# A change to a kernel

A Trainium2 kernel in Tile. Each change is traced through the code before it is run; then its result is given, and at the end why.

## The inputs

From the reference program:

~~~python
D_MODEL = 1024
BATCH = 1
SEQ = 512
DEPTH = 1
D_MIX = D_MODEL
MLA_HEADS = 4
MLA_NOPE = 128
MLA_ROPE = 64
MLA_QK = MLA_NOPE + MLA_ROPE
MLA_V = 128
MLA_Q_LORA = 384
MLA_KV_LORA = 256
DIFF_HEADS = 4
DIFF_DQK = 64
DIFF_DV = 2 * DIFF_DQK
IN_MLA = MLA_Q_LORA + MLA_KV_LORA + MLA_ROPE
IN_DIFF_Q = DIFF_HEADS * 2 * DIFF_DQK
IN_DIFF_V = DIFF_HEADS * DIFF_DV
IN_COLS = IN_MLA + 2 * IN_DIFF_Q + IN_DIFF_V
ROPE_THETA = 10000.0
Q_BLOCK = 128
RMS_EPS = 1e-6
PEER_HEADS = 8
PEER_NKEYS = 128
PEER_EXPERTS = PEER_NKEYS * PEER_NKEYS
PEER_DK_HALF = 128
PEER_TOPK = 16
PEER_CHUNK = 128
ADA_INIT = 0.2
DEPTH_2 = 2
N_A_LAYERS = DEPTH_2 // 2
N_B_LAYERS = DEPTH_2 - N_A_LAYERS
EPS = 1e-6
EXPAND = 2
CONV_D = EXPAND * D_MODEL
CONV_WIDTH = 3
N_HEADS = 16
HEAD_DIM = D_MODEL // N_HEADS
N_KV_GROUPS = 4
HEADS_PER_GROUP = N_HEADS // N_KV_GROUPS
ATTN_D = N_HEADS * HEAD_DIM
KV_D = N_KV_GROUPS * HEAD_DIM
N_BRANCH = 3
N_KV_STREAMS = 6
ROT_DIM = HEAD_DIM // 4
CMP_BLOCK = 32
def setup_inputs(seed=0):
    out = dict(first_inputs(seed))
    for name, value in second_inputs(seed + 1).items():
        if name != "x":
            out[name + "_2"] = value
    return out
def setup_inputs(seed=0):
    import zlib
    import numpy as np
    out = dict(_drawn_inputs(seed))
    spreads = {}
    factors = {'norm1_g': 8.0,
     'mla_q_lat_g': 8.0,
     'mla_w_q_up': 3.76,
     'mla_kv_lat_g': 8.0,
     'mla_q_g': 8.0,
     'mla_k_g': 8.0,
     'diff_q_g': 8.0,
     'diff_k_g': 8.0,
     'diff_lq1': 62.761,
     'diff_lk1': 6.235,
     'diff_lq2': 5.731,
     'diff_lk2': 2.947,
     'diff_subln_g': 8.0,
     'norm2_g': 8.0,
     'a_norm_2': 5.342,
     'kv_norm_2': 64.0,
     'cmp_pos_k_2': 58.207,
     'cmp_pos_v_2': 30.624,
     'b_norm_2': 64.0,
     'final_norm_2': 29.814}
    for name, (base, spread) in spreads.items():
        noise = np.random.default_rng([zlib.crc32(name.encode()), seed]).standard_normal(out[name].shape)
        drawn = base * np.exp(spread * noise) if base else spread * noise
        out[name] = __import__('jax').numpy.asarray(drawn.astype(out[name].dtype))
    for name, factor in factors.items():
        out[name] = (out[name] * factor).astype(out[name].dtype)
    return out
~~~

## The kernel

This version passes the check below. Parts that the changes do not touch are left out, as marked.

~~~python
import math
from contextlib import ExitStack
import numpy as np
import concourse.bass as bass
import concourse.tile as tile
from concourse import mybir
from concourse._compat import with_exitstack
F32 = mybir.dt.float32
F32R = mybir.dt.float32r
BF = mybir.dt.bfloat16
I32 = mybir.dt.int32
U32 = mybir.dt.uint32
AF = mybir.ActivationFunctionType
OP = mybir.AluOpType
AX = mybir.AxisListType
PSUM = bass.MemoryType.PSUM
DRAM = bass.MemoryType.DRAM
P = 128
S = 512
NT = S // P
D = 1024
KD = D // P
EPS = 1e-6
# ... lines 24 to 29 stand in the diff
GU = 1.6
VB = 8
NGA = 2
A4 = 1.2
NR = ()
QB = (3, 0, 2, 1)
SB = 4
PB = 2
OB = 2
TR = ()
A5 = 1.2
# ... lines 41 to 50 left out
ALL = slice(0, S)
HALVES = (slice(0, HALF), slice(HALF, S))
class Ctx:
    LOAD_AHEAD = 2
    SPLIT_AHEAD = 1
    def __init__(self, tc, a):
# ... lines 57 to 59 left out
        self.raw, self.hl = {}, {}
        self.bg, self.bg2 = [], []
        self.vpool = None
        self.rate2 = 0
        self.norm = self.behind = None
        self.credit = self.credit2 = 0
    def add_unit(self, key, srcs, n, split=True, shape=None):
        self.pos[key] = len(self.units)
        self.units.append((key, srcs, n, split))
    def _load(self, i):
        key, src, n, split = self.units[i]
        if self.vpool is not None and key[0] == "V":
# ... lines 72 to 75 left out
        if len(src.shape) == 3:
            view = view.rearrange("p (a b) -> p a b", a=src.shape[1])
        self.nc.sync.dma_start(view, src)
        self.raw[i] = t
    def _split(self, i):
        key, src, n, split = self.units[i]
        if not split:
            return
        r = self.raw.pop(i)
        hi = self.wpool.tile([P, 1024], F32R, name="whi", bufs=self.SPLIT_AHEAD + 2)
        lo = self.wpool.tile([P, 1024], F32R, name="wlo", bufs=self.SPLIT_AHEAD + 2)
        self.nc.scalar.activation(hi[:, :n], r[:, :n], AF.Copy)
        self.last = self.nc.vector.tensor_tensor(lo[:, :n], r[:, :n], hi[:, :n].bitcast(F32), op=OP.subtract)
        if self.behind is not None:
# ... lines 90 to 110 left out
    def later(self, gen):
        self.bg.append(gen)
# ... lines 113 to 129 left out
    def drain2(self):
        while self.bg2:
            self.credit2 = self._work(self.bg2, 1.0)
# ... lines 133 to 137 left out
    def drain_to(self, n):
        while len(self.bg) > n:
            self.credit = self._work(self.bg, 1.0)
    def drain(self):
        while self.bg:
            self.credit = self._work(self.bg, 1.0)
# ... lines 144 to 155 left out
    def gemm_halves(self, jobs, act, done=None, after=None):
        jobs = [(o, [(self.get(key), k0) for key, k0 in us]) for o, us in jobs]
# ... lines 158 to 168 left out
    def gemm_t(self, keys, outs, act, N, pump=3.0):
# ... lines 170 to 178 left out
    def halves(self, hi, lo, src, eng=None):
        self.nc.scalar.activation(hi, src, AF.Copy)
        self.nc.vector.tensor_tensor(lo, src, hi.bitcast(F32), op=OP.subtract)
    def rstd(self, ssq, n, out):
        self.nc.scalar.activation(out, ssq, AF.Sqrt, bias=self.eps, scale=1.0 / n)
        self.nc.vector.reciprocal(out, out)
class Modulation:
# ... lines 186 to 198 left out
    def later(self, j, room, ps):
        c, nc, acc = self.c, self.c.nc, room()
        for k in range(KD):
            w = c.wpool.tile([P, 1024], F32, name="wraw", bufs=c.LOAD_AHEAD + 2)
            nc.sync.dma_start(w, c.a["ada_w"][k * P:(k + 1) * P, j * D:(j + 1) * D])
            yield 0.0
            self.add(acc, w, k)
            yield 1.2
        for b in range(KD):
            nc.tensor.matmul(ps[:, b:b + 1], acc[:, b * P:(b + 1) * P], c.ones[:, 0:1], start=True, stop=True)
        o = slice(8 * j, 8 * j + 8)
        nc.vector.tensor_tensor(self.mod[:, o], ps, self.b[:, o], op=OP.add)
        yield 0.1
def bcast(ap, n):
    return bass.AP(tensor=ap.tensor, offset=ap.offset, ap=[[0, n]] + list(ap.ap))
def load_consts(c, ctx):
# ... lines 215 to 222 left out
    c.identb = cp.tile([P, P], BF, name="identb")
    nc.vector.tensor_copy(c.identb, c.ident)
    c.maskb = cp.tile([P, P], BF, name="maskb")
    nc.gpsimd.memset(c.maskb, 0.0)
    nc.gpsimd.affine_select(c.maskb, c.maskb, pattern=[[-1, P]], compare_op=OP.is_ge, fill=NEG,
                            base=0, channel_multiplier=1)
class Norm:
    def __init__(self, c, psp, x, ps="ps", bufs=None):
        self.c, self.x = c, x
        self.bank = lambda: psp.tile([P, S], F32, name=ps, bufs=bufs)
        self.scope = ExitStack()
        c.ctx.push(self.scope)
        self.pool = self.scope.enter_context(c.tc.tile_pool(name="norm", bufs=1, side="right"))
        self.acc = self.pool.tile([P, S], F32, name="acc")
        self.r = self.pool.tile([P, S], F32, name="r")
        self.rows = slice(0, P)
        root = self.pool.tile([P, 1], F32, name="root")
        c.nc.scalar.activation(root, c.eps, AF.Sqrt)
    def square(self, k, ts, first=False):
        nc = self.c.nc
        for t in range(ts.start, ts.stop, HALF):
            a, x = self.acc[:, t:t + HALF], self.x[:, k, t:t + HALF]
            if first:
                nc.scalar.activation(a, x, AF.Square)
            else:
                sq = self.pool.tile([P, HALF], F32, name="sq", bufs=2)
                nc.scalar.activation(sq, x, AF.Square)
                nc.vector.tensor_tensor(a, a, sq, op=OP.add)
    def finish(self, ts):
        nc, pool = self.c.nc, self.pool
        for t in range(ts.start, ts.stop, HALF):
# ... lines 254 to 259 left out
            nc.scalar.activation(y, pb[:, HALF:HALF + n], AF.Sqrt, bias=self.c.eps, scale=1.0 / D)
            nc.vector.tensor_scalar(v, pb[:, HALF:HALF + n], 1.0 / D, EPS, op0=OP.mult, op1=OP.add)
            nc.vector.reciprocal(y, y)
# ... lines 263 to 266 left out
            nc.vector.tensor_tensor(d, self.c.ident[:, None, :].to_broadcast([P, n, P]),
                                    y[:, :, None].to_broadcast([P, n, P]), op=OP.mult)
            nc.tensor.matmul(pb[:, :HALF], self.c.ones, d.rearrange("p t n -> p (t n)"), start=True, stop=True)
            nc.scalar.activation(self.r[:, t:t + HALF], pb[:, :HALF], AF.Copy)
        return self
    def whole(self):
        nc, row = self.c.nc, self.bank()
        for k in range(KD):
            sq = self.pool.tile([P, S], F32, name="sqs", bufs=2)
            nc.scalar.activation(sq, self.x[:, k, :], AF.Square)
            nc.tensor.matmul(row[0:1, :], self.c.ones[:, 0:1], sq, start=k == 0, stop=k == KD - 1)
        self.rows = slice(0, 1)
        nc.scalar.activation(self.acc[0:1, :], row[0:1, :], AF.Copy)
        return self.finish(ALL)
    def scale(self, k, ts, g, sh, act):
        c, nc = self.c, self.c.nc
        t1 = self.pool.tile([P, S], F32, name="nt", bufs=2)[:, :ts.stop - ts.start]
        nc.vector.scalar_tensor_tensor(t1, self.x[:, k, ts], g[:, k:k + 1], self.r[:, ts], op0=OP.mult, op1=OP.mult)
        hi, lo = act[0][:, k, ts], act[1][:, k, ts]
        if sh is None:
            c.halves(hi, lo, t1)
        else:
            nc.scalar.activation(hi, t1, AF.Identity, bias=sh[:, k:k + 1])
            c.last = nc.vector.scalar_tensor_tensor(lo, t1, sh[:, k:k + 1], hi.bitcast(F32), op0=OP.add, op1=OP.subtract)
    def apply(self, g, sh, act):
# ... lines 292 to 307 stand in the diff
        for s in range(len(stages) - 1, -1, -1):
            j = step - s
            if 0 <= j < n:
                st[j] = stages[s](j, st.get(j))
        if bg:
# ... lines 313 to 320 stand in the diff
        g1n = pool.tile([P, KD], F32, name="g1n")
        nc.gpsimd.dma_start(g1n, a["norm1_g"])
        modps = psm.tile([P, 48], F32, name="modps")
        act = (pool.tile([P, KD, S], F32R, name="act_hi"), pool.tile([P, KD, S], F32R, name="act_lo"))
        norm = Norm(c, psp, xres).whole()
        first = pool.tile([P, NT, S], F32, name="vM").rearrange("p (h j) n -> p h j n", h=2)
        two = [pool.tile([P, NT, 768], F32, name="raw", bufs=2).rearrange("p t n -> p (t n)") for _ in range(2)]
        ring = [t[:, i * D:(i + 1) * D] for i in range(3) for t in two]
        for n in ("qT", "kT"):
            t = pool.tile([P, 4, S], F32, name=n).rearrange("p t n -> p (t n)")
            ring += [t[:, :D], t[:, D:]]
        ge = pool.tile([P, KD], F32, name="ge")
        both = lambda t: t[:, 0:2 * KD].rearrange("p (j b) -> p j b", j=2)
        for hf in range(2):
            for k in range(KD):
                w = ring[(hf * KD + k) % len(ring)].rearrange("p (j n) -> p j n", j=2)
                src = a["ada_w"][k * P:(k + 1) * P, 0:2 * D].rearrange("p (j n) -> p j n", j=2)
                ada_dma = nc.sync.dma_start(w, src[:, :, hf * S:(hf + 1) * S])
                op = ada.add(first[:, hf], w, k)
                if hf == 0 and k == SP0:
                    c.behind = op
                if hf == 1 and k == SP1:
                    c.in_turn(op, c.last)
            for k in range(4 * hf, 4 * hf + 4):
                if k % 2 == 0:
                    for b in (k, k + 1):
                        for j in range(2):
                            nc.tensor.matmul(modps[:, j * KD + b:j * KD + b + 1],
                                             first[:, hf, j, (b % 4) * P:(b % 4 + 1) * P], c.ones[:, 0:1], start=True,
                                             stop=True)
                    two_ = slice(k, k + 2)
                    nc.vector.tensor_tensor(both(mod)[:, :, two_], both(modps)[:, :, two_], both(ada.b)[:, :, two_],
# ... lines 353 to 355 left out
                if hf and k == 4:
                    c.behind = op
                norm.scale(k, ALL, ge, mod, act)
            if hf == 0:
                last = c.last
                c.ahead(("w_in", 2, 0))
# ... lines 362 to 374 left out
        g_mq = gload("mla_q_g", 192)
# ... lines 376 to 381 left out
        scope.close()
        norm.scope.close()
        pool1 = scope.enter_context(tc.tile_pool(name="pa1", bufs=1))
        SC_M, SC_D = 192.0 ** -0.5, 64.0 ** -0.5
        table(nc.vector.tensor_scalar(g_mq, g_mq, SC_M, None, op0=OP.mult))
        table(nc.vector.tensor_scalar(g_dq, g_dq, SC_D, None, op0=OP.mult))
        table(nc.vector.tensor_scalar(g_sub, g_sub, 1.0 - LAMBDA_INIT, None, op0=OP.mult))
        table(nc.vector.tensor_tensor(g_mq[:, :128], g_mq[:, :128], g_mk[:, :128], op=OP.mult))
        def rope_tab(name, g):
            t = pool.tile([P, 2, NT, 64], F32, name="rt_" + name)
            for hf in range(2):
                o = slice(hf * 32, hf * 32 + 32)
                q = slice(32 - hf * 32, 64 - hf * 32)
                gb = g[:, None, o].to_broadcast([P, NT, 32])
                go = g[:, None, q].to_broadcast([P, NT, 32])
                table(nc.vector.tensor_tensor(t[:, 0, :, o], rope[:, :, 0:32], gb, op=OP.mult))
                if hf == 0:
# ... lines 399 to 403 left out
        rt_mq = rope_tab("mq", g_mq[:, 128:192])
        rt_mk = rope_tab("mk", g_mk[:, 128:192])
        rt_dq = rope_tab("dq", g_dq)
        rt_dk = rope_tab("dk", g_dk)
        def rotate(dsts, x, tab, tb, G):
            t1 = pool.tile([P, S], F32, name="rot1", bufs=1)
            t2 = pool.tile([P, S], F32, name="rot2", bufs=1)
            out, tmp = [t[:, :G * 64].rearrange("p (g d) -> p g d", g=G) for t in (t1, t2)]
            cosb = tab[:, 0, tb, None, :].to_broadcast([P, G, 64])
            nc.vector.tensor_tensor(out, x, cosb, op=OP.mult)
            for hf in range(2):
                o = slice(hf * 32, hf * 32 + 32)
                q = slice(32 - hf * 32, 64 - hf * 32)
                nc.vector.tensor_tensor(tmp[:, :, o], x[:, :, q],
                                        tab[:, 1, tb, None, o].to_broadcast([P, G, 32]), op=OP.mult)
            for dst in dsts:
                nc.vector.tensor_tensor(dst, out, tmp, op=OP.add)
        def vt(name, keys, N, act_in):
            outs = [psp.tile([P, S], F32, name="ps") for _ in range(NT)]
            c.gemm_t(keys, [o[:, :N] for o in outs], act_in, N)
            return outs
        def evac(dst, outs, N):
            for tb in range(NT):
                if tb in EV:
# ... lines 428 to 437 stand in the diff
                put(b0, n, pt)
        latT = {}
        def lat(name, raw, N, g, nb):
            ssq = pool.tile([P, NT], F32, name="ssq" + name)
            junk = pool.tile([P, 768], F32, name="nsq", bufs=2)
            for tb in range(NT):
                nc.scalar.activation(junk[:, :N], raw[:, tb, :N], AF.Square, accum_out=ssq[:, tb:tb + 1])
            yield 1.5
            rs = pool.tile([P, NT], F32, name="rs" + name)
            c.rstd(ssq, N, rs)
            yield 1.5
            hi = pool1.tile([P, nb, S], F32R, name=name + "T_hi")
            lo = pool1.tile([P, nb, S], F32R, name=name + "T_lo")
            latT[name] = (hi, lo)
            for tb in range(NT):
                nc.vector.scalar_tensor_tensor(raw[:, tb, :N], raw[:, tb, :N], rs[:, tb:tb + 1], g,
                                               op0=OP.mult, op1=OP.mult)
                if tb % 2:
                    yield 1.5
            def src(i):
                b, tb = divmod(i, NT)
                return raw[:, tb, b * P:(b + 1) * P]
            def put(b0, n, pt):
                c.halves(hi[:, b0 // NT, :], lo[:, b0 // NT, :], pt)
            for b in range(nb):
                transposes(lambda i: src(b * NT + i), NT, lambda b0, n, pt: put(b * NT, n, pt))
                yield 1.5
        dT = {}
        qkT = {}
        def heads64(raw, ssq, rs, G, n0=0):
            junk = pool.tile([P, 768], F32, name="nsq", bufs=2)
            for tb in range(NT):
                nc.scalar.activation(junk[:, :G * 64], raw[:, tb, n0:n0 + G * 64], AF.Square)
                nc.vector.tensor_reduce(ssq[:, tb, :], junk[:, :G * 64].rearrange("p (g d) -> p g d", g=G),
                                        axis=AX.X, op=OP.add)
                if tb % 2:
                    yield 1.5
            c.rstd(ssq.rearrange("p a b -> p (a b)"), 64, rs.rearrange("p a b -> p (a b)"))
        def rot_heads(raw, rs, G, tab, n0=0, dst=None):
            for tb in range(NT):
                xv = raw[:, tb, n0:n0 + G * 64].rearrange("p (g d) -> p g d", g=G)
                nc.vector.tensor_tensor(xv, xv, rs[:, tb, :, None].to_broadcast([P, G, 64]), op=OP.mult)
                rotate([xv] if dst is None else dst(tb), xv, tab, tb, G)
                yield 1.5
        def diff_qk(name, raw, tab):
            ssq = pool.tile([P, NT, 8], F32, name="ssqd", bufs=2)
            rs = pool.tile([P, NT, 8], F32, name="rsd", bufs=2)
            yield from heads64(raw, ssq, rs, 8)
            yield 1.5
            dst = pool.tile([P, 4, S], F32, name="qT" if name == "dq" else "kT")
            dT[name] = dst
            yield from rot_heads(raw, rs, 8, tab)
            for h in range(4):
                transposes(lambda i: raw[:, i, h * P:(h + 1) * P], NT,
# ... lines 492 to 497 stand in the diff
        outs = project(2, 512)
        c.behind = None
        evac(raw_dq[:, :, :512], outs, 512)
        for j in (2, 3, 4):
            c.later2(ada.later(j, lambda: pool.tile([P, D], F32, name="adacc", bufs=1), modps[:, 16 + 8 * (j - 2):24 + 8 * (j - 2)]))
        c.rate2 = A4
        c.later(diff_qk("dq", raw_dq, rt_dq))
        raw_dk = pool.tile([P, NT, 768], F32, name="raw", bufs=2)
        outs = project(3, 512)
        evac(raw_dk[:, :, :512], outs, 512)
        c.later(diff_qk("dk", raw_dk, rt_dk))
        outs = project(0, 384)
        c.drain_to(1)
        raw_q = pool.tile([P, NT, 768], F32, name="raw", bufs=2)
        evac(raw_q[:, :, :384], outs, 384)
        c.later(lat("q", raw_q, 384, gq_lat, 3))
        raw_kv = pool1.tile([P, NT, 320], F32, name="rawkv")
        outs = project(1, 320)
        evac(raw_kv, outs, 320)
        c.later(lat("kv", raw_kv, 256, gkv_lat, 2))
        kpeT = pool.tile([P, S], F32, name="kpeT")
        def kpe():
            ssq = pool.tile([P, NT, 1], F32, name="ssqp")
            rs = pool.tile([P, NT, 1], F32, name="rsp")
            yield from heads64(raw_kv, ssq, rs, 1, 256)
            yield 1.5
            kp2 = pool1.tile([P, NT, 2, 64], F32, name="kp2")
            yield from rot_heads(raw_kv, rs, 1, rt_mk, 256, lambda tb: [kp2[:, tb, i:i + 1, :] for i in range(2)])
            transposes(lambda i: kp2[:, i, :, :].rearrange("p a b -> p (a b)"), NT,
# ... lines 527 to 548 stand in the diff
        dump("vm", vm)
        lam = pool.tile([P, 4], F32, name="lam")
        junk = pool.tile([P, 64], F32, name="lj")
        for i in range(2):
            nc.vector.scalar_tensor_tensor(junk, lqk[:, 2 * i, :], 1.0, lqk[:, 2 * i + 1, :], op0=OP.mult,
                                           op1=OP.mult, accum_out=lam[:, i:i + 1])
# ... lines 555 to 637 stand in the diff
        c.drain()
        dump("od", od)
        qT = pool.tile([P, 4, S], F32, name="qT")
        kT = pool.tile([P, 4, S], F32, name="kT")
        for h in range(4):
            transposes(lambda i: raw_mq[:, i, h * 192:h * 192 + 128], NT,
                       lambda b0, n, pt: nc.scalar.activation(qT[:, h, :], pt, AF.Copy))
# ... lines 645 to 650 stand in the diff
        dump("mqT", qT)
        dump("mkT", kT)
        dump("kpeT", kpeT)
# ... lines 654 to 660 stand in the diff
            nc.tensor.matmul(s_[:, qb * P:n], c.identb, c.maskb, start=False, stop=True)
# ... lines 662 to 678 stand in the diff
        for h in range(4):
            for qb in range(NT):
                nc.vector.scalar_tensor_tensor(od[:, qb, h, :], od[:, qb, h, :], rso[:, qb * 4 + h:qb * 4 + h + 1],
                                               g_sub, op0=OP.mult, op1=OP.mult)
            transposes(lambda i: od[:, i, h, :], NT,
# ... lines 684 to 689 stand in the diff
                                           op1=OP.add)
            norm.square(m, ts, m == 0)
        outs = {}
        for m in range(KD):
            outs[m] = psp.tile([P, S], F32, name="ps")
            if m >= KD - 2:
                continue
            c.gemm_w(("w_out", m), outs[m], mixed)
            add(m, outs[m], ALL)
            c.pump2(A2)
        c.gemm_halves([(outs[m], [(("w_out", m), 0)]) for m in (6, 7)], mixed, lambda j, o, ts: add(6 + j, o, ts), norm.finish)
        c.drain2()
        c.rate2 = 0
        dump("x1", xres)
def units_a(c):
# ... lines 705 to 720 stand in the diff
NCAND = 50
LOWEST = -3.0e38
def phase_peer(c, xres, xscope, mod, dump):
    tc, nc, a = c.tc, c.nc, c.a
    stack = ExitStack()
    dram = stack.enter_context(tc.tile_pool(name="spill", bufs=1, space=DRAM))
    NC_ = ND // 32
    Gd = dram.tile([NC_, P, P * 32], F32, name="Gd")
    Ad = [dram.tile([P, 4 * ND], F32, name=f"Ad{g}") for g in range(32)]
    xd = dram.tile([P, KD, S], F32, name="xd")
    nc.gpsimd.dma_start(xd, xres)
    gpool = stack.enter_context(tc.tile_pool(name="pg", bufs=1))
    with tc.tile_pool(name="pe", bufs=1) as pool, ExitStack() as psc, \
            ExitStack() as vscope, ExitStack() as sscope, ExitStack() as rscope:
        psp = psc.enter_context(tc.tile_pool(name="pse", bufs=1, space=PSUM))
# ... lines 736 to 745 left out
        with tc.tile_pool(name="pe0", bufs=1) as pool0:
# ... lines 747 to 750 left out
            first = [psp.tile([P, S], F32, name="mm", bufs=3) for _ in range(2)]
            c.gemm_halves([(o, [(("peer_q", hp), 0)]) for hp, o in enumerate(first)], act)
            for hf in range(2):
                pt = psp.tile([P, S], F32, name="tp", bufs=1)
                for k in range(4):
                    kk = 4 * hf + k
# ... lines 757 to 759 left out
                    nc.tensor.transpose(pt[:, k * P:(k + 1) * P], hs, c.ident)
                nc.scalar.activation(hG[:, hf * S:(hf + 1) * S], pt, AF.Copy)
        norm.scope.close()
        xscope.close()
        dump("h2", act)
        pool = spool = sscope.enter_context(tc.tile_pool(name="pe1", bufs=1))
        rpool = rscope.enter_context(tc.tile_pool(name="pr", bufs=1, side="right"))
# ... lines 767 to 771 left out
        def top16(vals, idx, src, width, tmp):
            nc.vector.max(vals[:, 0:8], src)
            nc.vector.max_index(idx[:, 0:8], vals[:, 0:8], src)
            nc.vector.match_replace(tmp, vals[:, 0:8], src, LOWEST)
            nc.vector.max(vals[:, 8:16], tmp)
            nc.vector.max_index(idx[:, 8:16], vals[:, 8:16], tmp)
        def keys16(hp, s_):
# ... lines 779 to 782 left out
        def select(tb):
# ... lines 784 to 818 left out
            sm = pool.tile([P, 8], F32, name="gss", bufs=1)
# ... lines 820 to 848 left out
            pt = psp.tile([P, S], F32, name="tp", bufs=1)
# ... lines 850 to 887 left out
        def gather():
# ... lines 889 to 893 left out
            for h in range(8):
                sl = slice(16 * h, 16 * h + 16)
                for j in range(16 * h, 16 * h + 16):
                    u = rows(a["peer_u_rows"], j, "ug", 3)
                    junk = gpool.tile([P, D], BF, name="gjunk", bufs=1)
                    c.in_turn(nc.vector.scalar_tensor_tensor(junk, u, 1.0, hG, op0=OP.mult, op1=OP.mult,
                                                             accum_out=aG[:, j:j + 1]))
# ... lines 901 to 911 left out
        def scores(hp):
            def f(qT):
# ... lines 914 to 917 left out
                s_ = pool.tile([P, S], F32, name="s_", bufs=2)
# ... lines 919 to 937 left out
        for tb in (3, 0, 1, 2):
# ... lines 939 to 942 left out
        for grp in range(32):
            ga = gpool.tile([P, 4, ND], F32, name="ga", bufs=NGA)
            for j in range(4):
                if not sel_left and vpool is None:
                    sscope.close()
                    vpool = vscope.enter_context(tc.tile_pool(name="pv", bufs=1))
# ... lines 949 to 956 left out
        c.drain()
        if vpool is None:
            sscope.close()
            vpool = vscope.enter_context(tc.tile_pool(name="pv", bufs=1))
        rscope.close()
        psc.close()
        psp = psc.enter_context(tc.tile_pool(name="psv", bufs=1, space=PSUM))
# ... lines 964 to 990 left out
        with tc.tile_pool(name="pvr", bufs=1, side="right") as c.vpool:
            weight(0)
            for i in range(P):
# ... lines 994 to 1004 left out
                else:
                    c.drain2()
# ... lines 1007 to 1018 left out
        def turn(m):
            nc.tensor.transpose(y[m][:, ND:S], yG[:, m * P:(m + 1) * P], c.ident)
            add(m, HALVES[1])
# ... lines 1022 to 1038 left out
def phase_conv(c, xres, dump):
    tc, nc, a = c.tc, c.nc, c.a
    with tc.tile_pool(name="cv", bufs=1) as pool, tc.tile_pool(name="psc", bufs=8, space=PSUM) as psp:
# ... lines 1042 to 1052 left out
            norm.bank = lambda: psp.tile([P, S], F32, name="ps")
# ... lines 1054 to 1059 left out
            o = psp.tile([P, S], F32, name="ps")
# ... lines 1061 to 1067 left out
        pair = [psp.tile([P, S], F32, name="ps") for _ in range(2)]
# ... lines 1069 to 1089 left out
            o = psp.tile([P, S], F32, name="ps")
# ... lines 1091 to 1105 left out
def phase_nsa(c, xres, xscope, out, dump):
    tc, nc, a = c.tc, c.nc, c.a
    SCALE = 64.0 ** -0.5
    with tc.tile_pool(name="ns", bufs=1) as pool, ExitStack() as scope0, ExitStack() as scope:
# ... lines 1110 to 1133 left out
        psp = scope.enter_context(tc.tile_pool(name="psn", bufs=8, space=PSUM))
        p1 = scope.enter_context(tc.tile_pool(name="ns1", bufs=1))
# ... lines 1136 to 1138 left out
            o = psp.tile([P, S], F32, name="ps")
# ... lines 1140 to 1143 left out
        for kv in range(2):
# ... lines 1145 to 1150 left out
        for kv in range(2):
            cS[kv] = p1.tile([P, 4, S], F32, name="cS", bufs=2)
            if kv == 0:
                os = [psp.tile([P, S], F32, name="ps") for _ in range(2)]
# ... lines 1155 to 1164 left out
            sw = psp.tile([P, S], F32, name="ps")
# ... lines 1166 to 1172 left out
        def put_k(br, m, o):
            _, kr = rope_d(o, 1.0)
# ... lines 1175 to 1188 left out
        for kv in range(2):
            w2, pos = small[kv]
            acc = p1.tile([P, 256], F32, name="pacc")
            hps = [psp.tile([P, S], F32, name="ps") for _ in range(2)]
# ... lines 1193 to 1205 left out
            bps = psp.tile([P, S], F32, name="ps")
            for jb in range(2):
                nc.tensor.matmul(bps[:, jb:jb + 1], acc[:, jb * P:(jb + 1) * P], c.ones[:, 0:1], start=True, stop=True)
            bias = p1.tile([P, 2], F32, name="cbias")
# ... lines 1210 to 1217 left out
                kp = psp.tile([P, S], F32, name="ps")
# ... lines 1219 to 1224 left out
                vp = psp.tile([P, S], F32, name="ps")
# ... lines 1226 to 1234 left out
        outs = [psp.tile([P, S], F32, name="ps") for _ in range(NT)]
        c.gemm_t([(("w_kv_v", u), 2 * u, 2) for u in range(4)], outs, act, S)
        put_k(*prev)
        for tb in range(NT):
# ... lines 1239 to 1246 left out
        psp = scope.enter_context(tc.tile_pool(name="psq", bufs=8, space=PSUM))
        qscope = ExitStack()
        Qpool = qscope.enter_context(tc.tile_pool(name="nsq", bufs=1, side="right"))
# ... lines 1250 to 1252 left out
        p1 = scope.enter_context(tc.tile_pool(name="ns2", bufs=1))
# ... lines 1254 to 1256 left out
        gt = psp.tile([P, S], F32, name="ps")
        for tb in range(NT):
# ... lines 1259 to 1261 left out
        def put_q(m, o):
# ... lines 1263 to 1268 left out
            s_ = psp.tile([P, S], F32, name="ps")
# ... lines 1270 to 1275 left out
            mx = p1.tile([P, 8], F32, name="cmx", bufs=2)
# ... lines 1277 to 1280 left out
            sm = p1.tile([P, 8], F32, name="csm", bufs=2)
# ... lines 1282 to 1289 left out
        def turn_c(m, e):
            pt = psp.tile([P, S], F32, name="ps")
# ... lines 1292 to 1314 left out
        with tc.tile_pool(name="psx", bufs=1, space=PSUM) as psp, tc.tile_pool(name="nsx", bufs=1) as p1:
# ... lines 1316 to 1318 left out
        psp = scope.enter_context(tc.tile_pool(name="psz", bufs=8, space=PSUM))
        p1 = scope.enter_context(tc.tile_pool(name="ns3", bufs=1))
# ... lines 1321 to 1333 left out
        outs = {}
        for m in range(KD):
            outs[m] = psp.tile([P, S], F32, name="ps")
# ... lines 1337 to 1341 left out
def attend(c, pool, psp, Q, Khi, Klo, V, vbd, pcT, gates, sz, Y):
    nc = c.nc
    jobs = [(m, qb, i) for m in range(KD) for qb in QB for i in range(2)]
    O = {}
    def both(pl, name, n, bufs):
        if 2 * n <= S:
            t = pl.tile([P, S], F32, name=name, bufs=bufs)
            return [t[:, :n], t[:, n:2 * n]], t[:, :2 * n]
        return [pl.tile([P, S], F32, name=name, bufs=bufs)[:, :n] for _ in range(2)], None
    def f_s(j, st):
        m, qb, i = jobs[j]
        h, g, n = 2 * m + i, m // 2, (qb + 1) * P
        ss, one = both(psp, "s", n, SB)
# ... lines 1355 to 1360 left out
    def f_p(j, st):
        m, qb, i = jobs[j]
        h, n = 2 * m + i, (qb + 1) * P
        ss, one = st
        mx = pool.tile([P, 2], F32, name="amx", bufs=4)
        sm = pool.tile([P, 2], F32, name="asm", bufs=4)
# ... lines 1367 to 1371 left out
        p, _ = both(pool, "aP", n, 4)
# ... lines 1373 to 1382 left out
    def f_t(j, p):
        m, qb, i = jobs[j]
        n = (qb + 1) * P
        pts, one = both(psp, "pt", n, PB)
# ... lines 1387 to 1390 left out
        for br, (dst, src) in enumerate(zip(ws, pts) if one is None else [(w1, one)]):
# ... lines 1392 to 1396 left out
    def f_o(j, ws):
        m, qb, i = jobs[j]
        g = m // 2
        t = slice(qb * P, (qb + 1) * P)
        if i == 0 and qb == QB[0]:
            O[m] = psp.tile([P, S], F32, name="o", bufs=OB)
# ... lines 1403 to 1466 left out
def _layout(i):
# ... lines 1468 to 1497 left out
    kv = i["w_kv_2"].reshape(D, 6, 256)
# ... lines 1499 to 1549 left out
~~~

## The check

Each version is built for the chip and then run in the instruction-level simulator with its race detector on. The run must end, and the outputs must be finite and agree with the reference within bounds. A version can fail by a data race, a semaphore race, a deadlock, NaN or inf, wrong values, a read of memory that it has not written, or a refusal by the build. The simulator fills memory that was never written with NaN and refuses most reads of bytes that still belong to an earlier tile. Tile gives a tile its slot at its first write; tiles of one tag take their slots in the order in which the code first writes them, while other ready work may be reordered; a deadlock over slots is found when the kernel is built.

## Change 1, to the kernel above

~~~diff
--- before.py
+++ after.py
@@ -24,6 +24,11 @@
 NEG = -1e30
 ND = 384
 SP0 = 4
+SA = 4
+PA = 2
+OA = 2
+A6 = 1.2
+QA = (0, 1, 2, 3)
 SP1 = 2
 PRIO = 0
 ACT_HOT = 3
@@ -292,16 +297,6 @@
         for ts in HALVES:
             for k in range(KD):
                 self.scale(k, ts, g, sh, act)
-def attn_softmax(c, pool, s, n, sums=None):
-    nc = c.nc
-    mx = pool.tile([P, 1], F32, name="amx", bufs=4)
-    nc.vector.tensor_reduce(mx, s, axis=AX.X, op=OP.max, negate=True)
-    p = pool.tile([P, S], F32, name="aP", bufs=4)
-    sm = pool.tile([P, 1], F32, name="asm", bufs=4)
-    nc.scalar.activation(p[:, :n], s, AF.Exp, bias=mx, scale=1.0, accum_out=sm)
-    rs = pool.tile([P, 1], F32, name="ars", bufs=8)
-    nc.vector.reciprocal(rs, sm)
-    return p, rs, sm
 def pipeline(n, stages, bg=None):
     st = {}
     for step in range(n + len(stages) - 1):
@@ -313,8 +308,9 @@
             bg()
 def phase_a(c, xres, mod, dump):
     tc, nc, a = c.tc, c.nc, c.a
-    with tc.tile_pool(name="pa", bufs=1) as pool, tc.tile_pool(name="psa", bufs=7, space=PSUM) as psp, \
-            tc.tile_pool(name="psm", bufs=1, space=PSUM) as psm, ExitStack() as scope:
+    with tc.tile_pool(name="pa", bufs=1) as pool, ExitStack() as scope, ExitStack() as pscope:
+        psp = pscope.enter_context(tc.tile_pool(name="psa", bufs=7, space=PSUM))
+        psm = pscope.enter_context(tc.tile_pool(name="psm", bufs=1, space=PSUM))
         ada = c.ada = Modulation(c, mod)
         for k in range(0, KD, 2):
             nc.sync.dma_start(xres[:, k:k + 2, :], a["xT"][:, k:k + 2, :])
@@ -428,10 +424,11 @@
                     nc.vector.tensor_copy(dst[:, tb, :], outs[tb][:, :N])
                 else:
                     nc.scalar.activation(dst[:, tb, :], outs[tb][:, :N], AF.Copy)
+        psx = None
         def transposes(src, nblk, put):
             for b0 in range(0, nblk, 4):
                 n = min(4, nblk - b0)
-                pt = psp.tile([P, S], F32, name="ps")
+                pt = psp.tile([P, S], F32, name="ps") if psx is None else psx.tile([P, S], F32, name="s", bufs=SA)
                 for b in range(n):
                     s_ = src(b0 + b)
                     nc.tensor.transpose(pt[:, b * P:(b + 1) * P], s_, c.ident)
@@ -492,6 +489,36 @@
                            lambda b0, n, pt: nc.scalar.activation(dst[:, h, :], pt, AF.Copy))
                 if h % 2:
                     yield 1.5
+        def mla_qk(raw_mq, raw_mk):
+            qpe = raw_mk[:, :, 512:768]
+            ssq = pool.tile([P, NT, 8], F32, name="ssqd", bufs=2)
+            rs = pool.tile([P, NT, 8], F32, name="rsd", bufs=2)
+            ssp = pool.tile([P, NT, 4], F32, name="ssqe")
+            rsp = pool.tile([P, NT, 4], F32, name="rse")
+            for tb in range(NT):
+                for src, o in ((raw_mq, 0), (raw_mk, 4)):
+                    j1 = pool.tile([P, 768], F32, name="nsq", bufs=2)
+                    n = 768 if o == 0 else 512
+                    nc.scalar.activation(j1[:, :n], src[:, tb, :n], AF.Square)
+                    w = n // 4
+                    jv = j1[:, :n].rearrange("p (h d) -> p h d", h=4)
+                    nc.vector.tensor_reduce(ssq[:, tb, o:o + 4], jv[:, :, 0:128], axis=AX.X, op=OP.add)
+                    if o == 0:
+                        nc.vector.tensor_reduce(ssp[:, tb, :], jv[:, :, 128:192], axis=AX.X, op=OP.add)
+                yield 1.5
+            c.rstd(ssq.rearrange("p a b -> p (a b)"), 128, rs.rearrange("p a b -> p (a b)"))
+            c.rstd(ssp.rearrange("p a b -> p (a b)"), 64, rsp.rearrange("p a b -> p (a b)"))
+            yield 1.5
+            for tb in range(NT):
+                for h in range(4):
+                    v = raw_mq[:, tb, h * 192:h * 192 + 128]
+                    nc.vector.scalar_tensor_tensor(v, v, rs[:, tb, h:h + 1], g_mq[:, :128], op0=OP.mult, op1=OP.mult)
+                    v = raw_mk[:, tb, h * P:(h + 1) * P]
+                    nc.scalar.activation(v, v, AF.Copy, scale=rs[:, tb, 4 + h:5 + h])
+                xv = raw_mq[:, tb, :].rearrange("p (h d) -> p h d", h=4)[:, :, 128:192]
+                nc.vector.tensor_tensor(xv, xv, rsp[:, tb, :, None].to_broadcast([P, 4, 64]), op=OP.mult)
+                rotate([qpe[:, tb, :].rearrange("p (h d) -> p h d", h=4)], xv, rt_mq, tb, 4)
+                yield 1.5
         def project(g, n):
             return vt("", [(("w_in", g, u), 2 * u, 2) for u in range(4)], n, act)
         raw_dq = pool.tile([P, NT, 768], F32, name="raw", bufs=2)
@@ -527,22 +554,24 @@
                        lambda b0, n, pt: nc.scalar.activation(kpeT, pt, AF.Copy))
             yield 1.5
         c.later(kpe())
+        c.rate2 = A5
+        c.drain_to(2)
+        raw_mq = pool.tile([P, NT, 768], F32, name="raw", bufs=2)
+        for hf in range(2):
+            outs = vt("q_up", [(("q_up", hf, 0), 0, 2), (("q_up", hf, 1), 2, 1)], 384, latT["q"])
+            evac(raw_mq[:, :, hf * 384:(hf + 1) * 384], outs, 384)
+        c.drain_to(1)
+        raw_mk = pool.tile([P, NT, 768], F32, name="raw", bufs=2)
+        outs = vt("kv_up_k", [(("kv_up", 0), 0, 2)], 512, latT["kv"])
+        evac(raw_mk[:, :, :512], outs, 512)
+        c.later(mla_qk(raw_mq, raw_mk))
+        vm = pool.tile([P, NT, S], F32, name="vM")
+        outs = vt("kv_up_v", [(("kv_up", 1), 0, 2)], 512, latT["kv"])
+        evac(vm, outs, 512)
+        c.rate2 = A6
         outs = project(4, 512)
         vd = pool.tile([P, NT, S], F32, name="vT")
         evac(vd, outs, 512)
-        c.rate2 = A5
-        raw_mq = pool.tile([P, NT, 768], F32, name="raw", bufs=2)
-        for hf in range(2):
-            outs = vt("q_up", [(("q_up", hf, 0), 0, 2), (("q_up", hf, 1), 2, 1)], 384, latT["q"])
-            if hf == 0:
-                c.drain()
-            evac(raw_mq[:, :, hf * 384:(hf + 1) * 384], outs, 384)
-        raw_mk = pool.tile([P, NT, 768], F32, name="raw", bufs=2)
-        outs = vt("kv_up_k", [(("kv_up", 0), 0, 2)], 512, latT["kv"])
-        evac(raw_mk[:, :, :512], outs, 512)
-        vm = pool.tile([P, NT, S], F32, name="vM")
-        outs = vt("kv_up_v", [(("kv_up", 1), 0, 2)], 512, latT["kv"])
-        evac(vm, outs, 512)
         dump("dqT", dT["dq"])
         dump("dkT", dT["dk"])
         dump("vd", vd)
@@ -555,83 +584,72 @@
         nc.scalar.activation(lam[:, 0:2], lam[:, 0:2], AF.Exp)
         nc.vector.scalar_tensor_tensor(lam[:, 2:3], lam[:, 1:2], -LAMBDA_INIT, lam[:, 0:1], op0=OP.add,
                                        op1=OP.subtract)
-        qpe = raw_mk[:, :, 512:768]
-        def mla_qk():
-            ssq = pool.tile([P, NT, 8], F32, name="ssqd", bufs=2)
-            rs = pool.tile([P, NT, 8], F32, name="rsd", bufs=2)
-            ssp = pool.tile([P, NT, 4], F32, name="ssqe")
-            rsp = pool.tile([P, NT, 4], F32, name="rse")
-            for tb in range(NT):
-                for src, o in ((raw_mq, 0), (raw_mk, 4)):
-                    j1 = pool.tile([P, 768], F32, name="nsq", bufs=2)
-                    n = 768 if o == 0 else 512
-                    nc.scalar.activation(j1[:, :n], src[:, tb, :n], AF.Square)
-                    w = n // 4
-                    jv = j1[:, :n].rearrange("p (h d) -> p h d", h=4)
-                    nc.vector.tensor_reduce(ssq[:, tb, o:o + 4], jv[:, :, 0:128], axis=AX.X, op=OP.add)
-                    if o == 0:
-                        nc.vector.tensor_reduce(ssp[:, tb, :], jv[:, :, 128:192], axis=AX.X, op=OP.add)
-                yield 1.5
-            c.rstd(ssq.rearrange("p a b -> p (a b)"), 128, rs.rearrange("p a b -> p (a b)"))
-            c.rstd(ssp.rearrange("p a b -> p (a b)"), 64, rsp.rearrange("p a b -> p (a b)"))
-            yield 1.5
-            for tb in range(NT):
-                for h in range(4):
-                    v = raw_mq[:, tb, h * 192:h * 192 + 128]
-                    nc.vector.scalar_tensor_tensor(v, v, rs[:, tb, h:h + 1], g_mq[:, :128], op0=OP.mult, op1=OP.mult)
-                    v = raw_mk[:, tb, h * P:(h + 1) * P]
-                    nc.scalar.activation(v, v, AF.Copy, scale=rs[:, tb, 4 + h:5 + h])
-                xv = raw_mq[:, tb, :].rearrange("p (h d) -> p h d", h=4)[:, :, 128:192]
-                nc.vector.tensor_tensor(xv, xv, rsp[:, tb, :, None].to_broadcast([P, 4, 64]), op=OP.mult)
-                rotate([qpe[:, tb, :].rearrange("p (h d) -> p h d", h=4)], xv, rt_mq, tb, 4)
-                yield 1.5
-        c.later(mla_qk())
         scope.close()
         def bg():
             c.pump(A1)
             c.pump2(A3)
         pool2 = scope.enter_context(tc.tile_pool(name="pa2", bufs=1))
         mixed = (pool.tile([P, KD, S], F32R, name="act_hi"), pool.tile([P, KD, S], F32R, name="act_lo"))
+        c.drain2()
+        pscope.close()
+        psx = pscope.enter_context(tc.tile_pool(name="psat", bufs=1, space=PSUM))
         od = pool2.tile([P, NT, 4, P], F32, name="od")
         ssqo = pool.tile([P, NT * 4], F32, name="ssqo")
-        jobs = [(h, qb) for h in range(4) for qb in range(NT)]
+        jobs = [(h, qb) for h in range(4) for qb in QA]
+        O = {}
+        def both(pl, name, n, bufs):
+            if 2 * n <= S:
+                t = pl.tile([P, S], F32, name=name, bufs=bufs)
+                return [t[:, :n], t[:, n:2 * n]], t[:, :2 * n]
+            return [pl.tile([P, S], F32, name=name, bufs=bufs)[:, :n] for _ in range(2)], None
         def d_s(j, st):
             h, qb = jobs[j]
             n = (qb + 1) * P
-            ss = []
+            ss, one = both(psx, "s", n, SA)
             for i in range(2):
-                s_ = psp.tile([P, S], F32, name="ps")
                 r_ = slice(i * 64, i * 64 + 64)
-                nc.tensor.matmul(s_[:, :n], dT["dq"][r_, h, qb * P:n], dT["dk"][r_, h, :n], start=True, stop=False)
-                nc.tensor.matmul(s_[:, qb * P:n], c.identb, c.maskb, start=False, stop=True)
-                ss.append(s_)
-            return ss
+                nc.tensor.matmul(ss[i], dT["dq"][r_, h, qb * P:n], dT["dk"][r_, h, :n], start=True, stop=False)
+                nc.tensor.matmul(ss[i][:, qb * P:n], c.identb, c.maskb, start=False, stop=True)
+            return ss, one
         r1_of = {}
-        def d_p(j, ss):
+        def d_p(j, st):
             h, qb = jobs[j]
             n = (qb + 1) * P
-            (p1, r1, s1), (p2, r2, s2) = [attn_softmax(c, pool2, s_[:, :n], n) for s_ in ss]
-            nc.vector.tensor_scalar(r2, r2, lam[:, 2:3], s1, op0=OP.mult, op1=OP.mult)
-            nc.vector.scalar_tensor_tensor(p1[:, :n], p2[:, :n], r2, p1[:, :n], op0=OP.mult, op1=OP.add)
-            r1_of[j] = r1
+            ss, one = st
+            mx = pool2.tile([P, 2], F32, name="amx", bufs=4)
+            sm = pool2.tile([P, 2], F32, name="asm", bufs=4)
+            rs = pool2.tile([P, 2], F32, name="ars", bufs=8)
+            if one is not None:
+                nc.vector.tensor_reduce(mx, one.rearrange("p (b n) -> p b n", b=2), axis=AX.X, op=OP.max, negate=True)
+            else:
+                for i in range(2):
+                    nc.vector.tensor_reduce(mx[:, i:i + 1], ss[i], axis=AX.X, op=OP.max, negate=True)
+            (p1, p2), _ = both(pool2, "aP", n, 4)
+            for p, s_, i in ((p1, ss[0], 0), (p2, ss[1], 1)):
+                nc.scalar.activation(p, s_, AF.Exp, bias=mx[:, i:i + 1], scale=1.0, accum_out=sm[:, i:i + 1])
+            nc.vector.reciprocal(rs, sm)
+            nc.vector.tensor_scalar(rs[:, 1:2], rs[:, 1:2], lam[:, 2:3], sm[:, 0:1], op0=OP.mult, op1=OP.mult)
+            nc.vector.scalar_tensor_tensor(p1, p2, rs[:, 1:2], p1, op0=OP.mult, op1=OP.add)
+            r1_of[j] = rs[:, 0:1]
             return p1
-        def turn(p, qb):
-            n = (qb + 1) * P
-            pt = psp.tile([P, S], F32, name="ps")
-            for b in range(qb + 1):
+        def d_t(j, p):
+            n = (jobs[j][1] + 1) * P
+            pt = psx.tile([P, S], F32, name="pt", bufs=PA)
+            for b in range(n // P):
                 nc.tensor.transpose(pt[:, b * P:(b + 1) * P], p[:, b * P:(b + 1) * P], c.ident)
             w = pool2.tile([P, S], F32, name="aT", bufs=3)
             nc.scalar.activation(w[:, :n], pt[:, :n], AF.Copy)
             return w
-        def d_t(j, p):
-            return turn(p, jobs[j][1])
+        def o_of(h, qb):
+            if qb == QA[0]:
+                O[h] = psx.tile([P, S], F32, name="o", bufs=OA)
+            return O[h][:, qb * P:(qb + 1) * P]
         def d_o(j, w):
             h, qb = jobs[j]
-            o = psp.tile([P, S], F32, name="ps")
+            o = o_of(h, qb)
             for b in range(qb + 1):
-                nc.tensor.matmul(o[:, :P], w[:, b * P:(b + 1) * P], vd[:, b, h * P:(h + 1) * P], start=b == 0,
-                                 stop=b == qb)
-            nc.scalar.activation(od[:, qb, h, :], o[:, :P], AF.Copy, scale=r1_of[j])
+                nc.tensor.matmul(o, w[:, b * P:(b + 1) * P], vd[:, b, h * P:(h + 1) * P], start=b == 0, stop=b == qb)
+            nc.scalar.activation(od[:, qb, h, :], o, AF.Copy, scale=r1_of[j])
             jk = pool2.tile([P, P], F32, name="oj", bufs=2)
             nc.scalar.activation(jk, od[:, qb, h, :], AF.Square, accum_out=ssqo[:, qb * 4 + h:qb * 4 + h + 1])
         pipeline(len(jobs), [d_s, d_p, d_t, d_o], bg)
@@ -645,6 +663,7 @@
             transposes(lambda i: raw_mk[:, i, h * P:(h + 1) * P], NT,
                        lambda b0, n, pt: nc.vector.tensor_copy(kT[:, h, :], pt))
         qpT = pool2.tile([P, 2, S], F32, name="qpT")
+        qpe = raw_mk[:, :, 512:768]
         for h in range(2):
             transposes(lambda i: qpe[:, i, h * P:(h + 1) * P], NT,
                        lambda b0, n, pt: nc.scalar.activation(qpT[:, h, :], pt, AF.Copy))
@@ -654,7 +673,7 @@
         def m_s(j, st):
             h, qb = jobs[j]
             n = (qb + 1) * P
-            s_ = psp.tile([P, S], F32, name="ps")
+            s_ = psx.tile([P, S], F32, name="s", bufs=SA)
             nc.tensor.matmul(s_[:, :n], qT[:, h, qb * P:n], kT[:, h, :n], start=True, stop=False)
             r_ = slice(h % 2 * 64, h % 2 * 64 + 64)
             nc.tensor.matmul(s_[:, :n], qpT[r_, h // 2, qb * P:n], kpeT[r_, :n], start=False, stop=False)
@@ -662,17 +681,21 @@
             return s_
         def m_p(j, s_):
             n = (jobs[j][1] + 1) * P
-            p, r_, _ = attn_softmax(c, pool2, s_[:, :n], n)
-            nc.scalar.activation(p[:, :n], p[:, :n], AF.Copy, scale=r_)
+            mx = pool2.tile([P, 2], F32, name="amx", bufs=4)[:, 0:1]
+            sm = pool2.tile([P, 2], F32, name="asm", bufs=4)[:, 0:1]
+            nc.vector.tensor_reduce(mx, s_[:, :n], axis=AX.X, op=OP.max, negate=True)
+            p = pool2.tile([P, S], F32, name="aP", bufs=4)
+            nc.scalar.activation(p[:, :n], s_[:, :n], AF.Exp, bias=mx, scale=1.0, accum_out=sm)
+            nc.vector.reciprocal(sm, sm)
+            nc.vector.tensor_scalar(p[:, :n], p[:, :n], sm, None, op0=OP.mult)
             return p
         def m_o(j, w):
             h, qb = jobs[j]
-            o = psp.tile([P, S], F32, name="ps")
+            o = o_of(h, qb)
             for b in range(qb + 1):
-                nc.tensor.matmul(o[:, :P], vm[:, b, h * P:(h + 1) * P], w[:, b * P:(b + 1) * P], start=b == 0,
-                                 stop=b == qb)
-            t = slice(qb * P, (qb + 1) * P)
-            c.halves(mixed[0][:, h, t], mixed[1][:, h, t], o[:, :P])
+                nc.tensor.matmul(o, vm[:, b, h * P:(h + 1) * P], w[:, b * P:(b + 1) * P], start=b == 0, stop=b == qb)
+            if qb == QA[-1]:
+                c.halves(mixed[0][:, h, :], mixed[1][:, h, :], O[h])
         pipeline(len(jobs), [m_s, m_p, d_t, m_o], bg)
         rso = pool.tile([P, NT * 4], F32, name="rso")
         c.rstd(ssqo, 128, rso)
@@ -684,6 +707,8 @@
                        lambda b0, n, pt: c.halves(mixed[0][:, 4 + h, :], mixed[1][:, 4 + h, :], pt))
         dump("mixed", mixed)
         scope.close()
+        pscope.close()
+        psp = pscope.enter_context(tc.tile_pool(name="psao", bufs=8, space=PSUM))
         c.norm = norm = Norm(c, psp, xres)
         def add(m, o, ts):
             nc.vector.scalar_tensor_tensor(xres[:, m, ts], o[:, ts], mod[:, 16 + m:17 + m], xres[:, m, ts], op0=OP.mult,
@@ -705,16 +730,19 @@
     a = c.a
     w = a["w_in"].rearrange("(k p) n -> p k n", p=P)
     cols = [(0, 384), (384, 320), (704, 512), (1216, 512), (1728, 512)]
-    for g in (2, 3, 0, 1, 4):
+    def w_in(g):
         c0, n = cols[g]
         for u in range(4):
             c.add_unit(("w_in", g, u), w[:, 2 * u:2 * u + 2, c0:c0 + n], 2 * n)
+    for g in (2, 3, 0, 1):
+        w_in(g)
     q = a["mla_w_q_up"].rearrange("(k p) n -> p k n", p=P)
     for hf in range(2):
         c.add_unit(("q_up", hf, 0), q[:, 0:2, hf * 384:(hf + 1) * 384], 768)
         c.add_unit(("q_up", hf, 1), q[:, 2:3, hf * 384:(hf + 1) * 384], 384)
     for i in range(2):
         c.add_unit(("kv_up", i), a["kv_up"][i], 1024)
+    w_in(4)
     for m in range(KD):
         c.add_unit(("w_out", m), a["w_out"][m], 1024)
 CAND = [(0, 1, 16, 0), (1, 2, 8, 16), (2, 3, 5, 24), (3, 4, 4, 29), (4, 5, 3, 33), (5, 8, 2, 36), (8, 16, 1, 42)]
~~~

### Trace

1. The hunks, in order.
- Constants SA=4, PA=2, OA=2, A6 and QA=(0,1,2,3) are added.
- `attn_softmax` is removed.
- `phase_a` puts `psa` (7 banks) and `psm` (1 bank) under `pscope`.
- `transposes` selects `psp` or `psx` tag `s`.
- `mla_qk` moves up and takes arguments.
- q_up, kv_up_k and kv_up_v now come before `project(4)`. `c.drain()` gives way to `drain_to(2)` and `drain_to(1)`.
- After `scope.close()` come `c.drain2()`, `pscope.close()` and pool `psat` with tags s, pt and o.
- d_s, d_p, d_t, d_o, m_s, m_p and m_o are rewritten with `both` and `o_of`.
- `qpe` is named again later.
- `psao` with 8 banks serves w_out.
- `units_a` moves `w_in(4)` behind kv_up.

2. Unit order. The calls are project 2, 3, 0, 1, then q_up (0,0), (0,1), (1,0), (1,1), then kv_up 0 and 1, then project 4, then w_out. `units_a` now adds g 2, 3, 0, 1, the four q_up units, kv_up 0 and 1, `w_in(4)` and w_out. The orders agree entry by entry, so the prefetch is not asked for a unit out of turn.

3. Tag `raw`, two slots. The early pair `two` holds A and B. Then raw_dq takes A, raw_dk B, raw_q A, raw_mq B and raw_mk A.
- Is raw_dk finished before raw_mq's first write? The queue at the new place is at most [dk, lat q, lat kv, kpe]. `c.drain_to(2)` leaves at most lat kv and kpe, so dk is fully traced.
- raw_mk needs raw_q's last reader. That reader is lat q, which the same drain finished.
- `latT["q"]` is evaluated after that drain, and `latT["kv"]` after `c.drain_to(1)`, which leaves only kpe. Both keys exist and both generators have issued their last `c.halves`.

4. pool1 closing. kpe uses `raw_kv` and `kp2`, both from pool1, and the full `c.drain()` that used to come before `scope.close()` is gone. Can kpe be unfinished there? Its yields are 2 in heads64, 1, 4 in rot_heads and 1 at the end, so 8 x 1.5 = 12.
- After `drain_to(1)` there are three gemm_t calls with 1, 1 and 4 keys at `pump=3.0`. One pump per key gives 18, more than 12. The q_up calls before it (4 keys, 12) already cover lat kv's 9 and start kpe.
- The body of gemm_t is left out. If it pumped once per call, 9 might fall short. The existing sizing, 4 keys against diff_qk's 9 yields (13.5), suits one pump per key or finer. This is the thinnest place, and the printed lines lean to kpe having ended.
- mla_qk itself touches no pool1 tile and no PSUM, so it may run on past both closes. `c.drain()` after the first pipeline ends it before `raw_mq` is transposed.

5. Names. `psx = None` sits in phase_a's scope before `transposes`, and the later assignment rebinds the same closure cell, so calls after the close take tag `s`. `both` was a lambda used in the modulation loop. The new def comes after that loop, and no printed line needs the old one. `attn_softmax` has no remaining printed caller. `qpe` is bound inside mla_qk and again before the qpT transposes.

6. modps. `later` writes `ps` in `psm`. `c.drain2()` comes before `pscope.close()`, so the generators for j=2, 3 and 4 have issued their matmuls and the add that reads modps. Later `pump2` calls find an empty list.

7. Banks. psa+psm is 7+1 = 8, psat is 4+2+2 = 8 and psao is 8. `pipeline` runs stages from last to first, so d_p(j-1) is traced before d_s(j). The widest job (qb=3, n=512) needs two `s` tiles, and two live jobs need four. pt is written and copied in one stage. Tag o needs one bank per head, with two slots. No slot cycle appears.

8. d_s by hand. For qb=0, n=128, one bank holds columns 0:128 and 128:256. For qb=1, n=256, the halves fill 512 columns exactly. For qb=2, 2n=768 exceeds 512, so two tiles are used.
- Within a shared bank, does the second group's start destroy the first? The Trainium skill's PSUM page says the first matmul of a group clears written-bits over the bank, not data. Group 0 has already had its mask matmul with stop=True, so nothing accumulates onto it afterwards.

9. Row tiles. Scores use rows 0-63 for i=0 and 64-127 for i=1, now into one bank. The PSUM page warns that two TensorE writes from different row tiles into one bank can collide. The issue order is rows 0-63, then `c.identb` with K=128, then rows 64-127, then K=128 again. The full-height mask matmul shares rows with both neighbours, and the TensorE page has matmuls start and end in program order. The two disjoint row tiles are never adjacent, so they have no chance to run side by side.

10. d_p arithmetic. mx is [P,2], from `one` viewed as [P,2,n] or from two reductions. sm columns 0 and 1 come from the two exps, and rs is 1/sm. Column 1 becomes rs1*lam*sm0, then p1 += p2*rs1, and d_o scales by rs0. That equals p1/s1 + lam*p2/s2, as before. p2 and p1 are disjoint ranges when they share a tile. aP has 4 slots at two per job. d_t(j-2) is traced before d_p(j-1), so slots free up. ars has 8 slots against a two-step life. d_t receives a sliced p and indexes at most n columns.

11. d_o. O[h] is created at qb=0, and qb=1..3 write columns 128:256 to 384:512. Each group starts and stops before the next, so a later start clearing bits does no harm to finished data. ScalarE reads slice qb while TensorE goes on to slice qb+1 of the same bank. They share a tile, and same-bank accesses by two engines are serialized within a tensor.

12. m_o. Each of the four slices is written, then at qb=3 `c.halves` reads all 512 columns. QA[-1] is 3 and comes last for each h, so nothing unwritten is read. The output is [dv, tokens], matching mixed[:, h, :]. O is refilled at qb=0 of the second pipeline, so no stale handle from the first is used. m_p reads only column 0 of sm, which its exp wrote, and normalizes p on VectorE with an SBUF pointer scalar. That is legal.

13. Other tags. mixed reuses act_hi and act_lo. Its first write is in m_o, after project(4)'s last read of act was traced. vM held `first`, which modulation finished with long before vm. vT has no earlier printed user. ssqd and rsd serve dq, dk and mla_qk in order. amx, asm and ars grow by a few bytes a partition each, within their padded slots, so SBUF use does not grow.

14. Tail. `scope.close()` and `pscope.close()` follow the last transposes. w_out then takes 8 `ps` tiles plus one from each of the two norm.finish calls, which reuse tiles freed by `add`. Norm takes the new `psp`.

15. Weighing. No certain fault was met. The riskiest change is the missing full drain before pool1 closes, which could show as a build error. The pump count of 18 against 12 closes it only as far as gemm_t's hidden body allows. The riskiest new access is the pair of row tiles in one `s` bank, closed by the `c.identb, c.maskb` matmul between them. The forecast is a pass.

Verdict before the run: it passes the check (chance of passing: 83 in 100).

### Result

The version failed with a data race.

~~~text
PsumBankConflict: PSUM bank conflict (core 0): PE WRITE(s_1591) and the earlier PE WRITE(s_1591) both use PSUM bank 0, partitions 0-31, and nothing orders them: the earlier instruction is PE instruction #711 and engine PE is only synchronized with PE instructions through #710. PSUM collision: two Tensor Engine matmuls from different row tiles (stationary operands at SBUF partitions 0 and 64, tiling mode 64x128) write the same PSUM bank quadrant (partitions 0-127 and 0-127) without ordering. The PE array runs different row tiles of one tiling mode concurrently; on trn2 this is NRT error 1004 (PSUM_COLLISION) at 4 or more fp32 columns per matmul and silently wrong sums at 1-2 columns.
Prior Instruction I-1592 :  PE Matmult wait:S[Activation_49]>=153 out=[dt.float32@s_1591_set:[[512, 128], [1, 128]]] in=[dt.float32@kT_744_set:[[2048, 64], [1, 128]], dt.float32@qT_505_set:[[2048, 64], [1, 128]]] start_tensor_calc=True stop_tensor_calc=False tile_size=(64, 128) tile_position=(0, 0) 
Current Instruction I-1594 :  PE Matmult out=[dt.float32@s_1591_set+128:[[512, 128], [1, 128]]] in=[dt.float32@kT_744_set+131072:[[2048, 64], [1, 128]], dt.float32@qT_505_set+131072:[[2048, 64], [1, 128]]] start_tensor_calc=True stop_tensor_calc=False tile_size=(64, 128) tile_position=(64, 0) 
~~~

## Trying a fix

The message names two writes to `s_1591` in PSUM bank 0. Prior I-1592 is PE instruction #711, tile_position (0, 0), at offset 0. Current I-1594, tile_position (64, 0), writes at `+128` and is synchronized only through #710. The change's `both(psx, "s", n, SA)` returns two halves of one bank for n = 128 or 256, and the loop's `r_` puts the two score matmuls on rows 0-63 and 64-127. Step 9 saw the pair but took the mask matmul between them as an ordering; queue order does not order different row tiles of one tiling mode. Each needs its own bank, as before the change. Allocating two tiles in `d_s` supplies it without a wait between the matmuls. `m_s` writes only one 64-row tile per bank beside full-height matmuls, `o` and `pt` take full-height operands, and the `aP` pairing is in SBUF.

~~~diff
--- before.py
+++ after.py
@@ -606,5 +606,5 @@
             h, qb = jobs[j]
             n = (qb + 1) * P
-            ss, one = both(psx, "s", n, SA)
+            ss, one = [psx.tile([P, S], F32, name="s", bufs=SA)[:, :n] for _ in range(2)], None
             for i in range(2):
                 r_ = slice(i * 64, i * 64 + 64)
~~~

Rows 0-63 and 64-127 now write different banks, and a slot is refilled only after the softmax has read it. `d_p` takes its existing branch of two reductions. Every job now needs two `s` slots. Two live jobs need four, which is SA, and `d_p(j-1)` is traced before `d_s(j)`, so no slot cycle arises. PSUM stays at 4 + 2 + 2 banks. The remaining risk is a later fault that the stopped run hid; a pass is likelier. Chance of passing: 88 in 100.

The patched version passed the check.

The run confirms that separate banks for the two row tiles clear the conflict, and the check found no second fault behind it; the patched version was not run on a chip. The patch cures the fault. It gives up the packed score bank and the single reduction over both halves for qb=0 and 1, so the `if one is not None` branch in `d_p` is dead code. The paired `aP` tile stays.

## Why change 1 failed

Row tiles of one tiling mode may run together, so two of them must not write one PSUM bank quadrant unordered, even in disjoint columns. The message and the Trainium skill's PSUM page give this rule. Before the change, `s_ = psp.tile([P, S], F32, name="ps")` inside the loop gave each its own bank.

On a chip adjacent writes of this kind collide. Whether a 128-row matmul between them keeps them apart is settled by no page and was not run, so harm is unclear.

The trace in hindsight. Step 9 reached the exact place and closed it wrongly: "The two disjoint row tiles are never adjacent, so they have no chance to run side by side." It took "start and end in program order" for non-overlap. The TensorE page itself shows row tiles starting about 4 ns apart and overlapping, all in program order. The PSUM page leaves this synchronization to software. Step 15 then repeated the same closure as its reason for a pass.

The counts in steps 3, 4 and 7 hold on recounting, though the 18 in step 4 assumes one pump per key, and the body of `gemm_t` that would show this is left out. Step 4's doubt about pool1 did not come about: the patched version keeps that order of drains and closes.

To carry over. When a change packs several matmul outputs into one PSUM bank, compare the start partitions of their stationary operands: outputs from rows 0-63 and 64-127 in one tiling mode that fall in the same partition quadrant need separate banks, a wait or an explicit drain, and a full-height matmul between them must not be counted as that wait.
